# A change to a kernel

A Trainium2 kernel in Tile. Each change is traced through the code before it is run; then its result is given, and at the end why.

## The inputs

From the reference program:

~~~python
D_MODEL = 1024
BATCH = 1
SEQ = 1024
DEPTH = 2
CTX_LEN = 256
GRID_W = 64
BLOCK = 128
WINDOW = 128
RET_HEADS = 4
RET_DK = 128
RET_DV = 128
RET_W = RET_HEADS * RET_DV
HEAD_DIM = 64
WIN_Q_HEADS = 8
WIN_KV_HEADS = 2
AX_Q_HEADS = 8
AX_KV_HEADS = 2
WIN_W = WIN_Q_HEADS * HEAD_DIM
AX_W = AX_Q_HEADS * HEAD_DIM
ROPE_BASE = 10000.0
EPS = 1e-6
NEG = -1e30
IN_SIZES = (RET_HEADS * RET_DK, RET_HEADS * RET_DK, RET_W, RET_W,
            WIN_W, WIN_KV_HEADS * HEAD_DIM, WIN_KV_HEADS * HEAD_DIM, WIN_W,
            AX_W, AX_KV_HEADS * HEAD_DIM, AX_KV_HEADS * HEAD_DIM, AX_W,
            3 * D_MODEL)
IN_W = sum(IN_SIZES)
kernel_name = 'hybrid_retention_window_axial_dit_block'
_drawn_inputs = setup_inputs
def setup_inputs(seed: int = 0) -> dict:
    key = jax.random.key(seed)
    ks = jax.random.split(key, 20)
    f32 = jnp.float32
    nrm = lambda k, shp: jax.random.normal(k, shp, f32)
    base_decay = 1.0 - 2.0 ** (-5.0 - jnp.arange(RET_HEADS, dtype=f32))
    base_logit = jnp.log(base_decay / (1.0 - base_decay))
    return {
        'x': nrm(ks[0], (BATCH, SEQ, D_MODEL)),
        'c': nrm(ks[1], (BATCH, D_MODEL)),
        'ctx': nrm(ks[2], (BATCH, CTX_LEN, D_MODEL)),
        'c_ctx': nrm(ks[3], (D_MODEL,)),
        'norm_w': 1.0 + 0.02 * nrm(ks[4], (DEPTH, D_MODEL)),
        'w_mod': nrm(ks[5], (DEPTH, D_MODEL, 3 * D_MODEL)) * (0.5 * D_MODEL ** -0.5),
        'b_mod': 0.01 * nrm(ks[6], (DEPTH, 3 * D_MODEL)),
        'w_in': nrm(ks[7], (DEPTH, D_MODEL, IN_W)) * D_MODEL ** -0.5,
        'ret_decay_fwd': base_logit[None] + 0.05 * nrm(ks[8], (DEPTH, RET_HEADS)),
        'ret_decay_bwd': base_logit[None] + 0.05 * nrm(ks[9], (DEPTH, RET_HEADS)),
        'win_sink': 0.5 * nrm(ks[10], (DEPTH, WIN_Q_HEADS)),
        'ax_q_gain': 1.0 + 0.02 * nrm(ks[11], (DEPTH, HEAD_DIM)),
        'ax_k_gain': 1.0 + 0.02 * nrm(ks[12], (DEPTH, HEAD_DIM)),
        'w_proj_ret': nrm(ks[13], (DEPTH, RET_W, D_MODEL)) * RET_W ** -0.5,
        'w_proj_win': nrm(ks[14], (DEPTH, WIN_W, D_MODEL)) * WIN_W ** -0.5,
        'w_proj_ax': nrm(ks[15], (DEPTH, AX_W, D_MODEL)) * AX_W ** -0.5,
        'w_out': nrm(ks[16], (DEPTH, D_MODEL, D_MODEL)) * D_MODEL ** -0.5,
        'final_norm_w': 1.0 + 0.02 * nrm(ks[17], (D_MODEL,)),
    }
def setup_inputs(seed=0):
    import zlib
    import numpy as np
    out = dict(_drawn_inputs(seed))
    spreads = {}
    factors = {'norm_w': 8.0,
     'b_mod': 6.82,
     'win_sink': 8.0,
     'ax_q_gain': 8.0,
     'ax_k_gain': 8.0,
     'final_norm_w': 2.876}
    for name, (base, spread) in spreads.items():
        noise = np.random.default_rng([zlib.crc32(name.encode()), seed]).standard_normal(out[name].shape)
        drawn = base * np.exp(spread * noise) if base else spread * noise
        out[name] = __import__('jax').numpy.asarray(drawn.astype(out[name].dtype))
    for name, factor in factors.items():
        out[name] = (out[name] * factor).astype(out[name].dtype)
    return out
~~~

## The kernel

This version passes the check below. Parts that the changes do not touch are left out, as marked.

~~~python
from contextlib import ExitStack
import numpy as np
import concourse.bass as bass
import concourse.tile as tile
from concourse import mybir
F32 = mybir.dt.float32
F32R = mybir.dt.float32r
BF16 = mybir.dt.bfloat16
AF = mybir.ActivationFunctionType
ALU = mybir.AluOpType
AX = mybir.AxisListType
PSUM = bass.MemoryType.PSUM
D = 1024
S = 1024
L = 256
T = L + S
DEPTH = 2
KT = D // 128
CHUNKS = ((0, 256), (256, 512), (768, 512))
HD = 64
EPS = 1e-6
NEG = -1e30
LAG = 2
TAIL = 3
LEAD = 1.15
BESIDE = {(1, 256): 0.4, (1, 512): 1.0, (2, 256): 0.6, (2, 512): 2.2, "last": 2.0}
SWAP = [j ^ 1 for j in range(32)]
RQ, RK, RG, WQ, WK, WG, AQ, AK, AG, MG = 0, 4, 8, 12, 16, 17, 21, 25, 26, 30
NBLK = 54
C_ID, C_H128, C_SEL, C_MD, C_RM, C_JT, C_ONE, C_B64, C_CNT = 0, 128, 129, 130, 132, 136, 138, 139, 171
class Pool:
    def __init__(self, tc, name, side, **bufs):
        self.cm = tc.tile_pool(name=name, bufs=1, side=side, reuse_waits="tile")
        self.p = self.cm.__enter__()
        self.name = name
        self.bufs = bufs
        self.n = 0
        self.placed = {}
    def place(self, tag, cols, dtype=F32):
        self.placed[tag] = self.get(tag, cols, dtype)
    def get(self, tag, cols, dtype=F32):
        if tag in self.placed:
            return self.placed.pop(tag)
        self.n += 1
        return self.p.tile([128, cols], dtype, tag=tag, name=f"{self.name}_{tag}_{self.n}",
                           bufs=self.bufs.get(tag, 1))
    def close(self):
        self.cm.__exit__(None, None, None)
class Banks:
    def __init__(self, banks):
        self.b = banks
        self.i = 0
    def next(self):
        b = self.b[self.i % len(self.b)]
        self.i += 1
        return b
def interleave(main, side, lead=1.0):
# ... lines 58 to 61 left out
    i = j = 0
    while i < len(main) or j < len(side):
        if j >= len(side) or (i < len(main) and lead * a / tm <= b / tsd):
            a += main[i][0]
            main[i][1]()
# ... lines 67 to 71 left out
def mixed(*lists):
    out = []
    for li in lists:
        li = list(li)
        tot = sum(c for c, _ in li) or 1.0
        a = 0.0
        for c, f in li:
            out.append(((a + c / 2) / tot, len(out), c, f))
            a += c
    return [(c, f) for _, _, c, f in sorted(out, key=lambda x: x[:2])]
def run_all(steps):
    for _, f in steps:
        f()
def chunked(t):
    return t.rearrange("p (c i) -> p c i", i=128)
class Net:
    def __init__(self, ctx, tc, I, out):
        self.tc, self.nc, self.I, self.out = tc, tc.nc, I, out
        pp = ctx.enter_context(tc.tile_pool(name="pp", bufs=1, space=PSUM))
        dr = ctx.enter_context(tc.tile_pool(name="dr", bufs=1, space=bass.MemoryType.DRAM))
        self.bank = [pp.tile([128, 512], F32, name=f"bank{i}") for i in range(8)]
        self.gd = [dr.tile([4, 128, T], F32, name=f"gd{b}") for b in range(3)]
        self.vd = dr.tile([128, 10, 128], F32, name="vd")
        self.kd_ax = dr.tile([128, T], F32, name="kd_ax")
        self.rd = [dr.tile([8, 128], F32, name=f"rd{i}") for i in range(8)]
        self.xres = dr.tile([128, KT, T], F32, name="xres")
        self.thd = [dr.tile([128, T], F32, name=f"thd{b}") for b in range(24)]
        self.S = Pool(tc, "S", "left", raw=2, whi=8, wlo=8, t=6, g=2, s=6, e=2, w=2)
        ctx.callback(self.S.close)
        self.H = Pool(tc, "H", "left", h0=16, h1=16, h2=16)
        ctx.callback(self.H.close)
    def dma(self, out, in_):
        self.nc.sync.dma_start(out, in_)
    def tmp(self, n, dtype=F32):
        return self.S.get("t", 512, dtype)[:, :n]
    def small(self, n):
        return self.S.get("s", 24)[:, :n]
    def consts(self):
        nc, I = self.nc, self.I
        one = lambda name, cols, dt=F32: self.S.get(name, cols, dt)
        c = one("cst", C_CNT)
        self.dma(c, I["cst"])
        self.ident = c[:, C_ID:C_ID + 128]
        self.one128 = c[:, C_H128:C_H128 + 1].to_broadcast([128, 32])
        self.one1024 = c[:, C_SEL:C_SEL + 1].to_broadcast([128, 32])
        self.blk64 = c[:, C_B64:C_B64 + 32]
        self.selmod = c[:, C_MD:C_MD + 2]
        self.rowm = c[:, C_RM:C_RM + 4]
        self.one = c[:, C_ONE:C_ONE + 1].to_broadcast([128, 32])
        self.jt = c[:, C_JT:C_JT + 2]
        cb = one("cb", 512, BF16)
        self.identb = cb[:, 0:128]
        self.mask = cb[:, 128:512]
        nc.vector.tensor_copy(self.identb, self.ident)
        mk = self.tmp(384)
        self.dma(mk, I["mask"])
        nc.vector.tensor_copy(self.mask, mk)
        self.nh = one("nh", 8)
        nc.vector.memset(self.nh, -0.5)
        self.cpt = [one(f"cpt{i}", 68) for i in (0, 1)]
        for t in self.cpt:
            nc.vector.memset(t, 0.0)
        self.normw = one("normw", DEPTH * 8)
        self.dma(self.normw, I["normw"])
        self.bmod = one("bmod", DEPTH * 24)
        self.dma(self.bmod, I["bmod"])
        self.fw = one("fw", 8)
        self.dma(self.fw, I["fnw"])
        self.gain = one("gain", DEPTH * 4)
        for h in (0, 1):
            self.dma(self.gain[64 * h:64 * h + 64], I["gain"])
        self.sink = one("sink", DEPTH * 8)
        self.dma(self.sink, I["sink"].partition_broadcast(128))
        self.sink8 = one("sink8", DEPTH * 8)
        nc.vector.tensor_scalar(self.sink8, self.sink, 8.0, None, ALU.mult)
        self.mA = one("mA", DEPTH * 16)
        self.mB = one("mB", DEPTH * 16)
        self.mG = one("mG", DEPTH * 16)
        self.lg = one("lg", 16)
        self.kd = one("kd", 16)
        self.g128 = one("g128", 16)
    def decays(self):
        nc, I = self.nc, self.I
        a = self.small(16)
        self.dma(a, I["dec"].partition_broadcast(128))
        u, v, z, p = (self.small(16) for _ in range(4))
        ve = nc.vector
        ve.tensor_scalar(v, a, -1.0, None, ALU.mult)
        ve.tensor_tensor(v, v, a, ALU.max)
        nc.scalar.activation(u, v, AF.Exp, scale=-1.0)
        ve.tensor_scalar(z, u, 2.0, None, ALU.add)
        ve.reciprocal(z, z)
        ve.tensor_mul(z, z, u)
        ve.tensor_mul(v, z, z)
        ve.memset(p, 1.0 / 19)
        for k in range(8, -1, -1):
            ve.tensor_mul(p, p, v)
            ve.tensor_scalar(p, p, 1.0 / (2 * k + 1), None, ALU.add)
        ve.tensor_mul(p, p, z)
        ve.tensor_scalar(u, a, 0.0, None, ALU.min)
        ve.scalar_tensor_tensor(self.lg, p, -2.0, u, ALU.mult, ALU.add)
        nc.scalar.activation(self.g128, self.lg, AF.Exp, scale=128.0)
        for d in (0, 1):
            for l in range(DEPTH):
                o = (l * 2 + d) * 4
                ve.tensor_scalar(p[:, o:o + 4], self.lg[:, o:o + 4], self.jt[:, d:d + 1], None, ALU.mult)
        nc.scalar.activation(self.kd, p, AF.Exp)
        ve.tensor_scalar(self.kd, self.kd, 128.0 ** -0.5, None, ALU.mult)
    def mod_c(self, pool):
        nc = self.nc
        self.cs = pool.get("cs", KT * 32)
        c = self.small(2 * KT)
        th = self.small(2 * KT)
        self.dma(c, self.I["cv"])
        nc.scalar.activation(th, c, AF.Tanh, scale=0.5)
        nc.vector.tensor_scalar(th, th, 1.0, 0.5, ALU.add, ALU.mult)
        nc.vector.memset(self.cs, 0.0)
        nc.vector.tensor_tensor(self.cs.rearrange("p (k m) -> p k m", m=32)[:, :, 0:2],
                                th.rearrange("p (k m) -> p k m", m=2),
                                c.rearrange("p (k m) -> p k m", m=2), ALU.mult)
    def mod_piece(self, l, nch, pool, banks):
        nc = self.nc
        ps = banks.next()
        for q in range(4):
            w = pool.get("wm", 1024)
            self.dma(w, self.I["wmod"][l, nch, q])
            for k in (0, 1):
                kt = 2 * q + k
                g = kt % 4
                nc.tensor.matmul(ps[32 * g:32 * g + 32, :], self.cs[:, 32 * kt:32 * kt + 32],
                                 w[:, 512 * k:512 * k + 512], start=kt < 4, stop=kt >= 4,
                                 tile_position=(0, 32 * g))
        self.mod_out(l, nch, ps, banks)
    def mod_out(self, l, nch, ps, banks):
        nc = self.nc
        ms = self.tmp(512)
        nc.vector.tensor_copy(ms, ps)
        pt = banks.next()
        for j in range(4):
            nc.tensor.matmul(pt[:, 2 * j:2 * j + 2], ms[:, 128 * j:128 * j + 128], self.selmod,
                             start=True, stop=True)
        self.mod_add(l, nch, pt)
    def mod_add(self, l, nch, pt):
        nc = self.nc
        b0 = nch * 4
        part, k0 = b0 // 8, b0 % 8
        dst = (self.mB, self.mA, self.mG)[part][:, 16 * l + 2 * k0:16 * l + 2 * k0 + 8]
        dst3 = dst.rearrange("p (k s) -> p k s", s=2)
        bm = self.bmod[:, 24 * l + b0:24 * l + b0 + 4].unsqueeze(2).to_broadcast([128, 4, 2])
        nc.vector.tensor_tensor(dst3, pt[:, 0:8].rearrange("p (k s) -> p k s", s=2), bm, ALU.add)
        if part == 1:
            nw = self.normw[:, 8 * l + k0:8 * l + k0 + 4].unsqueeze(2).to_broadcast([128, 4, 2])
            nc.vector.scalar_tensor_tensor(dst3, dst3, 1.0, nw, ALU.add, ALU.mult)
        elif part == 2:
            nc.vector.tensor_scalar(dst, dst, 0.25, None, ALU.mult)
    def mod_gate(self, l, bank, banks, pool):
        nc = self.nc
        def part(nch, k0, o):
            ws = []
            for q in (0, 1):
                w = pool.get("wg", 512)
                self.dma(w.rearrange("p (k c) -> p k c", c=256),
                         self.I["wmod"][l, nch, k0 // 2 + q].rearrange("p (k c) -> p k c", c=512)[:, :, o:o + 256])
                ws += [w[:, 0:256], w[:, 256:512]]
            for g in range(4):
                kt = k0 + g
                nc.tensor.matmul(bank[32 * g:32 * g + 32, o:o + 256], self.cs[:, 32 * kt:32 * kt + 32], ws[g],
                                 start=kt < 4, stop=kt >= 4, tile_position=(0, 32 * g))
            if k0 and o:
                self.mod_out(l, nch, bank, banks)
        for nch in (4, 5):
            for o in (0, 256):
                for k0 in (0, 4):
                    yield 1.0, lambda nch=nch, k0=k0, o=o: part(nch, k0, o)
    def load_w(self, src, cols=1024):
        nc = self.nc
        hi, lo = [], []
        for o in range(0, cols, 512):
# ... lines 250 to 254 left out
            self.weng.tensor_tensor(lw, raw, h.bitcast(F32), ALU.subtract)
            hi.append(h)
            lo.append(lw)
        return hi, lo
    def proj_steps(self, banks, w, x, n, done, kts=KT):
        nc = self.nc
        ps = []
        def step(k):
            if k == 0:
                ps.append(banks.next())
            hi, lo = w
            xhi, xlo = self.h[x] if isinstance(x, int) else x
            o = 128 * (k % 4)
            a, b = hi[k // 4][:, o:o + 128], lo[k // 4][:, o:o + 128]
            nc.tensor.matmul(ps[0][:, :n], a, xhi[k], start=k == 0, stop=False)
            nc.tensor.matmul(ps[0][:, :n], a, xlo[k], start=False, stop=False)
            nc.tensor.matmul(ps[0][:, :n], b, xhi[k], start=False, stop=k == kts - 1)
            if k == kts - 1:
                done(ps[0])
        for k in range(kts):
            yield n / 800, lambda k=k: step(k)
    def unit(self, banks, w, c, done):
        return self.proj_steps(banks, w, c, CHUNKS[c][1], done)
    def blk(self, l, b):
        return self.load_w(self.I["win"][l, b])
    def v_unit(self, banks, ws, tt, done):
        nc = self.nc
        c = 0 if tt < 2 else 1 if tt < 6 else 2
        t0 = 128 * tt - CHUNKS[c][0]
        ps = []
        def step(k):
            if k == 0:
                ps.append(banks.next())
            hs, ls = self.h[c]
            w, o = ws[k // 4], 256 * (k % 2)
            hi, lo = w[0][k % 4 // 2][:, o:o + 256], w[1][k % 4 // 2][:, o:o + 256]
            xh, xl = hs[k][:, t0:t0 + 128], ls[k][:, t0:t0 + 128]
            nc.tensor.matmul(ps[0][:, :256], xh, hi, start=k == 0, stop=False)
            nc.tensor.matmul(ps[0][:, :256], xh, lo, start=False, stop=False)
            nc.tensor.matmul(ps[0][:, :256], xl, hi, start=False, stop=k == KT - 1)
            if k == KT - 1:
                done(ps[0])
        for k in range(KT):
            yield 0.33, lambda k=k: step(k)
    def col_sums(self, cp, mean, sq, n, start=True, stop=True):
        for g in range(4):
            self.nc.tensor.matmul(cp[32 * g:32 * g + 32, :n // 4], mean,
                                  sq.rearrange("p (b g i) -> p g b i", g=4, i=32)[:, g],
                                  start=start, stop=stop, tile_position=(0, 32 * g))
    def rstd(self, sums, n, t, parts=1):
        nc = self.nc
        m = n // 4
        nc.vector.transpose(t[:, :m], sums[:, :m])
        r = self.small(m // 32 * parts)
        view = t[:, :m].rearrange("p (b h i) -> p b h i", h=parts, i=32 // parts)[:, :, :, 0]
        nc.vector.tensor_scalar(r.rearrange("p (h b) -> p b h", h=parts), view, EPS, None, ALU.add)
        nc.gpsimd.tensor_tensor(r, r, self.nh[:, :m // 32 * parts], ALU.pow)
        return r
    def spread(self, bc, r, n):
        for b in range(n // 128):
            self.nc.tensor.matmul(bc[:, 128 * b:128 * b + 128], r[:, b:b + 1].to_broadcast([128, 128]),
                                  self.ident, start=True, stop=True)
    def broadcast(self, r, n, t, bank, parts=1):
        nb, p = n // 128, 128 // parts
        m = nb * parts
        self.nc.tensor.transpose(bank[0:m, 0:128], r, self.ident)
        self.nc.scalar.copy(t[0:m, 0:128], bank[0:m, 0:128])
        self.turn += 1
        d = self.rd[self.turn % len(self.rd)]
        self.dma(d[0:m], t[0:m, 0:128])
        for h in range(parts):
            self.dma(t[p * h:p * h + p, :n],
                     d[nb * h:nb * h + nb].rearrange("b i -> (b i)").partition_broadcast(p))
    def square(self, x, n):
        sq = self.tmp(n)
        self.nc.scalar.activation(sq, x, AF.Square)
        return sq
# ... lines 332 to 351 left out
    def retention(self, l, ctxq):
# ... lines 353 to 376 left out
        def tabs(d, s, n):
            if d == 0:
                return cos[:, s:s + n], sin[:, s:s + n]
            if s == 0:
                return cos[:, n - 1::-1], sin[:, n - 1::-1]
            hi = T - 1 - (s - L)
            return cos[:, hi:hi - n:-1], sin[:, hi:hi - n:-1]
        st = [dict() for _ in range(4)]
        cq = range(0 if ctxq else 1, 3)
        def rope(ps, outs, c):
            s, n = CHUNKS[c]
            sw = self.tmp(n)
            nc.vector.stream_shuffle(sw, ps[:, :n], SWAP)
            for d in (0, 1):
                cs, sn = tabs(d, s, n)
                o = outs[d][:, s:s + n]
                nc.vector.tensor_tensor(o, ps[:, :n], cs, ALU.mult)
                t2 = self.tmp(n)
                nc.gpsimd.tensor_tensor(t2, sw, sn, ALU.mult)
                eng = nc.gpsimd if d else nc.vector
                eng.tensor_tensor(o, o, t2, ALU.add)
        def v_pair(p):
            ws = []
            def load():
                ws.extend(self.first.pop(("v", q), None) or self.load_w(I["wv"][l, p, q]) for q in (0, 1))
            yield 0.0, load
            for tt in range(10):
                yield from self.v_unit(pu, ws, tt, lambda ps, tt=tt: nc.scalar.copy(vt[:, tt, :], ps[:, :256]))
        def block(h, b, cs, f):
            w = []
            yield 0.0, lambda: w.extend(self.first.pop(b + h, None) or self.blk(l, b + h))
            for c in cs:
                yield from self.unit(pu, w, c, lambda ps, c=c: f(ps, c))
        stages = []
        def fulls():
            stages.append(0)
            pool = P1 if len(stages) % 3 == 1 else P
            return [pool.get("full", T) for _ in range(2)]
        def k_proj(h):
            st[h]["k"] = fulls()
            return block(h, RK, range(3), lambda ps, c: rope(ps, st[h]["k"], c))
        def q_proj(h):
            st[h]["q"] = fulls()
            return block(h, RQ, cq, lambda ps, c: rope(ps, st[h]["q"], c))
        def g_proj(h):
            return block(h, RG, cq, lambda ps, c: st[h].__setitem__(("g", c), self.gate(ps, CHUNKS[c][1])))
        BW = (1, 0, 9, 8, 7, 6, 5, 4, 3, 2)
        def kv(h):
            live = []
            def keys(d, group):
                o = (l * 2 + d) * 4 + h
                k = st[h]["k"][d]
                n = 128 * len(group)
                ps = pk.next()
                for j, c in enumerate(group):
                    nc.tensor.transpose(ps[:, 128 * j:128 * j + 128], k[:, 128 * c:128 * c + 128], self.ident)
                kt = P.get("kt", 512)
                nc.scalar.activation(kt[:, :n], ps[:, :n], AF.Copy, scale=self.kd[:, o:o + 1])
                live.append(kt)
# ... lines 436 to 460 left out
        def heads(h):
# ... lines 462 to 503 left out
            def sums(c):
                n = CHUNKS[c][1]
                cp = pk.next()
                sq, u = live.pop(c)
                self.col_sums(cp, self.one128, sq, n)
                live[c] = (u, sq, self.rstd(cp, n, sq))
            def rows(c):
                u, t, r = live[c]
                self.broadcast(r, CHUNKS[c][1], t, pk.next())
            def final(c):
                s, n = CHUNKS[c]
                u, t, r = live.pop(c)
                nc.vector.tensor_tensor(u, u, t, ALU.mult)
                self.dma(self.gd[0][h, :, s:s + n], u)
# ... lines 518 to 531 left out
        k0, v0 = list(k_proj(0)), list(v_pair(0))
# ... lines 533 to 536 left out
        P = Pool(self.tc, f"retb{l}", "right", kt=2, qd=2, full=4, wg=2)
# ... lines 538 to 565 left out
    def gate(self, ps, n):
        nc = self.nc
        th = self.tmp(n)
        nc.scalar.activation(th, ps[:, :n], AF.Tanh, scale=0.5)
        sg = self.S.get("g", 512)[:, :n]
        nc.vector.scalar_tensor_tensor(sg, th, 1.0, ps[:, :n], ALU.add, ALU.mult)
        return sg
    def attention(self, l, ctxq, begin):
        nc, I = self.nc, self.I
        P = Pool(self.tc, f"att{l}", "right", X=2, x=2, P=3, Ph=LAG + 1, Pl=LAG + 1, th=2)
# ... lines 576 to 579 left out
        P.place("Pl", 512, F32R)
        Ys.append(P.get("Y1", 1024, F32R))
        Kd = [P.get(f"Kd{g}", T, F32R) for g in (0, 1)]
        V = P.get("V", 3840, F32R).rearrange("p (c b v) -> p c b v", b=6, v=64)
        Kl = [P.get(f"Kl{g}", T, F32R) for g in (0, 1)]
        Vf = V.rearrange("p c b v -> p c (b v)")
        cos, sin = P.get("cos", S), P.get("sin", S)
        pu, mx, psS, pv = (Banks(self.bank[i:i + 2]) for i in (0, 2, 4, 6))
        rows = (slice(0, 64), slice(64, 128))
        f32 = lambda t: t.bitcast(F32)
        self.weng = nc.gpsimd
        self.dma(cos, I["atab"][:, 0:S])
        self.dma(sin, I["atab"][:, S:2 * S])
        zero = self.S.get("t", 512)
        nc.vector.memset(zero, 0.0)
        for c0, m in ((0, 8), (8, 2)):
            z = zero[:, 0:64 * m].rearrange("p (c v) -> p c v", v=64)
            nc.vector.tensor_scalar(V[:, c0:c0 + m, 1], z, 1.0, None, ALU.add)
            nc.vector.tensor_copy(V[:, c0:c0 + m, 4], z)
        for g in (0, 1):
            other = rows[1 - g]
            p = 64 * (1 - g)
            for o, n in ((0, 512), (512, 512), (1024, 256)):
                nc.vector.tensor_copy(Kl[g][other, o:o + n], zero[other, 0:n])
                nc.vector.tensor_scalar(Kl[g][p:p + 4, o:o + n], zero[p:p + 4, 0:n], 1.0, None, ALU.add)
        for y in Ys:
            nc.vector.tensor_copy(y[:, 0:512], zero)
            nc.vector.tensor_copy(y[:, 512:1024], zero)
        def rope(ps, c, ax, gi, out):
            s, n = CHUNKS[c]
            src = ps[:, :n]
            sq = None
            if ax:
                sq = self.tmp(n)
# ... lines 614 to 617 left out
                src = xg
            elif not c:
                nc.scalar.copy(out, src)
            if c:
# ... lines 622 to 624 left out
                nc.vector.tensor_tensor(out, src, cos[:, p0:p0 + n], ALU.mult)
                nc.gpsimd.tensor_tensor(sw, sw, sin[:, p0:p0 + n], ALU.mult)
                nc.gpsimd.tensor_tensor(out, out, sw, ALU.add)
            return sq
        def norm_sums(sq, n):
            cp = mx.next()
            self.col_sums(cp, self.blk64, sq, n)
            return self.rstd(cp, n, sq, 2)
        def k_split(x, s, n):
            for g in (0, 1):
                a, b = rows[g], rows[1 - g]
                nc.scalar.copy(Kd[g][a, s:s + n], x[a])
                nc.vector.tensor_copy(Kd[g][b, s:s + n], x[a])
                eng = nc.gpsimd if g else nc.vector
                eng.tensor_tensor(Kl[g][a, s:s + n], x[a], f32(Kd[g][a, s:s + n]), ALU.subtract)
        def k_proj(ax, w):
            st = {}
            def proj(ps, c):
                x = self.tmp(CHUNKS[c][1])
                st[c] = [x, rope(ps, c, ax, 1, x)]
            def sums(c):
                st[c].append(norm_sums(st[c][1], CHUNKS[c][1]))
            def rows(c):
                x, t, r = st[c]
                self.broadcast(r, CHUNKS[c][1], t, mx.next(), 2)
            def fin(c):
                s, n = CHUNKS[c]
                x, t = st.pop(c)[:2]
                if ax:
                    nc.vector.tensor_tensor(x, x, t, ALU.mult)
                    self.dma(self.kd_ax[:, s:s + n], x)
                else:
                    k_split(x, s, n)
            for c in range(3):
                u = list(self.unit(pu, w, c, lambda ps, c=c: proj(ps, c)))
                if c > 1 and ax:
                    yield 0.1, lambda c=c: fin(c - 2)
                yield from u[:2]
                if c and ax:
                    yield 0.5, lambda c=c: sums(c - 1)
                yield from u[2:6]
                if c and ax:
                    yield 0.2, lambda c=c: rows(c - 1)
                yield from u[6:]
                if c and not ax:
                    yield 0.5, lambda c=c: fin(c - 1)
            if ax:
                yield 0.5, lambda: sums(2)
                yield 0.1, lambda: fin(1)
                yield 0.2, lambda: rows(2)
            yield 0.5, lambda: fin(2)
        def v_split(src, t0, m):
            s4 = src.rearrange("p (c b v) -> p c b v", c=m, v=64)
            h4, l4 = V[:, t0:t0 + m, 0:3:2, :], V[:, t0:t0 + m, 3:6:2, :]
            nc.scalar.copy(h4, s4)
            nc.vector.tensor_tensor(l4, s4, f32(h4), ALU.subtract)
        def v_stage():
            ws = []
            yield 0.0, lambda: ws.extend(self.load_w(I["wv"][l, 2, q]) for q in (0, 1))
            for tt in range(10):
                def f(ps, tt=tt):
                    v_split(ps[:, 0:128], tt, 1)
                    t = self.tmp(128)
                    nc.scalar.copy(t, ps[:, 128:256])
                    self.dma(self.vd[:, tt], t)
                yield from self.v_unit(pu, ws, tt, f)
        def swap_k():
            for s, n in ((0, 512), (512, 512), (1024, 256)):
                x = self.tmp(n)
                self.dma(x, self.kd_ax[:, s:s + n])
                k_split(x, s, n)
        def swap_v():
            for c0, m in ((0, 4), (4, 4), (8, 2)):
                t = self.tmp(128 * m)
                self.dma(t.rearrange("p (c v) -> p c v", v=128), self.vd[:, c0:c0 + m])
                v_split(t, c0, m)
        items = []
        for br in (1, 2):
            for t in range(4):
                for c in range(0 if ctxq else 1, 3):
                    items.append(dict(br=br, ax=br == 2, t=t, c=c, s=CHUNKS[c][0], n=CHUNKS[c][1], i=len(items)))
        first_ax = len(items) // 2
        wts = {}
        def weights(it, base):
            b = (base[1] if it["ax"] else base[0]) + it["t"]
            if b not in wts:
                wts[b] = self.blk(l, b)
            return wts[b]
        QB, GB = (WQ, AQ), (WG, AG)
        def q_stage(it):
            c, n, ax = it["c"], it["n"], it["ax"]
            def proj(ps):
                it["x"] = P.get("x", 512)[:, :n]
                it["sq"] = rope(ps, c, ax, 0, it["x"])
            w = weights(it, QB)
            yield from self.unit(pu, w, c, proj)
        def q_sums(it):
            if it["ax"]:
                it["qr"] = norm_sums(it["sq"], it["n"])
        def q_rows(it):
            if it["ax"]:
                self.broadcast(it.pop("qr"), it["n"], it["sq"], mx.next(), 2)
        def q_norm(it):
            if it["ax"]:
                nc.vector.tensor_tensor(it["x"], it["x"], it.pop("sq"), ALU.mult)
        def g_stage(it):
            w = weights(it, GB)
            return self.unit(pu, w, it["c"], lambda ps: it.__setitem__("g", self.gate(ps, it["n"])))
        def split(it):
            n = it["n"]
            x = it.pop("x")
            X = P.get("X", 1024, F32R)[:, 0:2 * n].rearrange("p (h i) -> p h i", i=n)
            Y = Ys[it["i"] % 2][:, 0:2 * n].rearrange("p (h i) -> p h i", i=n)
            it["X"], it["Y"] = X, Y
            for h in (0, 1):
                a, b = rows[h], rows[1 - h]
                nc.scalar.copy(X[a, h, :], x[a])
                eng = nc.vector if h else nc.gpsimd
                eng.tensor_tensor(X[b, h, :], x[a], f32(X[a, h, :]), ALU.subtract)
                nc.scalar.copy(Y[a, h, :], f32(X[a, h, :]))
            it["mt"] = self.small(24)
        def maxes(it, boundary=False):
            c, nq, win = it["c"], it["n"] // 128, not it["ax"]
            kc = {}
            def one(h, qt, i, k0, kn, b, b0, b1):
                mt = it["mt"].rearrange("p (h q x) -> p h q x", h=2, q=4)
                ps = mx.next()
                if boundary and i not in kc:
                    x = self.tmp(kn)
                    self.dma(x, self.kd_ax[:, k0:k0 + kn])
                    kc[i] = P.get("Ph", 512, F32R)
                    nc.scalar.copy(kc[i][:, :kn], x)
                a = rows[h] if boundary else slice(0, 128)
                rhs = kc[i][a, :kn] if boundary else Kd[h][:, k0:k0 + kn]
                ops = [(ps[:, :kn], it["X"][a, h, 128 * qt:128 * qt + 128], rhs)]
                if win and i:
                    if b0 < b:
                        ops.append((ps[:, 0:128], self.identb, self.mask[:, 256:384]))
                    if b1 > b:
                        ops.append((ps[:, kn - 128:kn], self.identb, self.mask[:, 0:128]))
                for x, op in enumerate(ops):
                    nc.tensor.matmul(*op, start=x == 0, stop=x == len(ops) - 1)
                nc.vector.reduce_max(mt[:, h, qt, i:i + 1], ps[:, :kn], AX.X)
            it["ns"] = 1 if c == 0 else 2 if win else 3
            for i in range(it["ns"]):
                for qt in range(nq):
                    b = b0 = b1 = 0
                    if c == 0:
                        k0, kn = 0, 256
                    elif not win:
                        k0, kn = ((0, 512), (512, 512), (1024, 256))[i]
                    elif i == 0:
                        k0, kn = 0, 256
                    else:
                        b = 4 * (c - 1) + qt
                        b0, b1 = max(b - 1, 0), min(b + 1, 7)
                        k0, kn = 256 + 128 * b0, 128 * (b1 - b0 + 1)
                    for h in (0, 1):
                        yield kn / 1000, lambda x=(h, qt, i, k0, kn, b, b0, b1): one(*x)
        def maxrows(it):
            ns, nq, t, win = it["ns"], it["n"] // 128, it["t"], not it["ax"]
            mt = it["mt"].rearrange("p (h q x) -> p h q x", h=2, q=4)[:, :, 0:nq, 0:ns]
            m = self.small(8).rearrange("p (h q) -> p h q", h=2)[:, :, 0:nq]
            nc.vector.reduce_max(m, mt, AX.X)
            cpt = self.cpt[it["i"] % 2]
            ps = mx.next()
            if win:
                o = 8 * l + 2 * t
                s8 = self.sink8[:, o:o + 2].unsqueeze(2).to_broadcast([128, 2, nq])
                nc.vector.tensor_tensor(m, m, s8, ALU.max)
            for h in (0, 1):
                v = cpt[:, 64 * (1 - h):64 * (1 - h) + nq]
                nc.vector.tensor_scalar(v.bitcast(F32R), m[:, h], -1.0, None, ALU.mult)
                if win:
                    nc.scalar.activation(it["mt"][:, nq * h:nq * h + nq], v, AF.Exp, scale=0.125,
                                         bias=self.sink[:, o + h:o + h + 1])
            it["w"] = self.S.get("w", 96)
            if win:
                pe = mx.next()
                nc.tensor.transpose(pe[0:2 * nq, 0:128], it["mt"][:, 0:2 * nq], self.ident)
                e = self.S.get("e", 128)
                nc.scalar.copy(e[0:2 * nq], pe[0:2 * nq, 0:128])
                for j in range(2 * nq):
                    self.dma(it["w"][4 * j:4 * j + 4, 64:96], e[j:j + 1].rearrange("p (g i) -> p g i", i=32))
            nc.tensor.transpose(ps[0:68, 0:128], cpt, self.ident)
            for h in (0, 1):
                a = slice(64 * (1 - h), 64 * (1 - h) + 4)
                nc.vector.tensor_tensor(chunked(it["Y"][a, h, :]),
                                        ps[a, 0:128].unsqueeze(1).to_broadcast([4, nq, 128]),
                                        self.rowm[a, 0:nq].unsqueeze(2).to_broadcast([4, nq, 128]), ALU.mult)
        def groups(it):
            c, n = it["c"], it["n"]
            if c == 0:
                return [[(h, kt, 0, 256, ()) for h in (0, 1)] for kt in (0, 1)]
            if it["ax"]:
                return [[(h, kt, 0, 512, ())] for kt in range(10) for h in (0, 1)]
            gs = [[(h, kt, 0, 512, ())] for kt in (0, 1) for h in (0, 1)]
            q0 = 4 * (c - 1)
            Mh, Ml = self.mask[:, 0:128], self.mask[:, 256:384]
            twos = []
            for b in range(max(q0 - 1, 0), min(q0 + 4, 7) + 1):
                lo, hi = max(b - 1, q0), min(b + 1, q0 + 3)
                if lo == hi:
                    if b < q0:
                        p = (2 + b, 0, 256, ((self.mask[:, 0:256], 0, 256),))
                    else:
                        p = (2 + b, 256, 256, ((self.mask[:, 128:384], 0, 256),))
                else:
                    ms = []
                    if lo == b - 1:
                        ms.append((Ml, 0, 128))
                    if hi == b + 1:
                        ms.append((Mh, 128 * (hi - lo), 128))
                    p = (2 + b, 128 * (lo - q0), 128 * (hi - lo + 1), tuple(ms))
                if p[2] == 256:
                    twos.append(p)
                else:
                    gs += [[(h,) + p] for h in (0, 1)]
            for p in twos:
                gs.append([(h,) + p for h in (0, 1)])
            return gs
        def main(it, after_scores=None):
            n, t, c, win = it["n"], it["t"], it["c"], not it["ax"]
            gs = groups(it)
            pvb = []
            started = [False, False]
            def scores(g):
                if not pvb:
                    pvb.extend([pv.next(), pv.next()])
                ps = psS.next()
                off = 0
                for (h, kt, q0, nq, ms) in g:
                    ksl = slice(128 * kt, 128 * kt + 128)
                    o = ps[:, off:off + nq]
                    kr = slice(0, 68) if h == 0 else slice(0, 128)
                    nc.tensor.matmul(o, Kd[h][:, ksl], it["X"][:, h, q0:q0 + nq], start=True, stop=False)
                    nc.tensor.matmul(o, Kl[h][kr, ksl], it["Y"][kr, h, q0:q0 + nq], start=False, stop=not ms)
                    for i, (m, mo, mn) in enumerate(ms):
                        nc.tensor.matmul(ps[:, off + mo:off + mo + mn], self.identb, m, start=False,
                                         stop=i == len(ms) - 1)
                    off += nq
                p, ph, pl = P.get("P", 512)[:, :off], P.get("Ph", 512, F32R)[:, :off], P.get("Pl", 512, F32R)[:, :off]
                nc.scalar.activation(p, ps[:, :off], AF.Exp, scale=0.125)
                nc.scalar.activation(ph, ps[:, :off], AF.Exp, scale=0.125)
                nc.vector.tensor_tensor(pl, p, f32(ph), ALU.subtract)
                return pl, ph
            def split_pieces(g, pp):
                off = 0
                for (h, kt, q0, nq, ms) in g:
                    yield h, kt, q0, nq, pp[1][:, off:off + nq], pp[0][:, off:off + nq]
                    off += nq
            def pv_mm(h, kt, q0, nq, x, lo=0, stop=False):
                nc.tensor.matmul(pvb[h][:, q0:q0 + nq], Vf[:, kt, 192 * lo + 64 * h:192 * lo + 64 * h + 128], x,
                                 start=not started[h], stop=stop)
                started[h] = True
            def values(g, pp):
                for h, kt, q0, nq, ph, pl in split_pieces(g, pp):
                    pv_mm(h, kt, q0, nq, ph)
                    pv_mm(h, kt, q0, nq, ph, 1)
                    pv_mm(h, kt, q0, nq, pl)
            tail = 1 if len(gs[-1]) == 2 else 2
            live = {}
            for i, g in enumerate(gs):
                def f(i=i, g=g):
                    live[i] = scores(g)
                    if i >= LAG:
                        values(gs[i - LAG], live.pop(i - LAG))
                yield sum(x[3] for x in g) / 512, f
            if after_scores:
                yield 0.0, after_scores
            def fin():
                for i in range(max(len(gs) - LAG, 0), len(gs) - tail):
                    values(gs[i], live.pop(i))
                ps = [x for i in range(len(gs) - tail, len(gs)) for x in split_pieces(gs[i], live[i])]
                for h, kt, q0, nq, ph, pl in ps:
                    pv_mm(h, kt, q0, nq, ph)
                    pv_mm(h, kt, q0, nq, ph, 1)
                for h, kt, q0, nq, ph, pl in ps:
                    pv_mm(h, kt, q0, nq, pl, stop=True)
                r, u, gate = self.tmp(n), self.tmp(n), it.pop("g")
                for h in (0, 1):
                    nc.vector.tensor_tensor(u[rows[h]], pvb[h][rows[h], :n], gate[rows[h]], ALU.mult)
                    a = slice(64 * (1 - h), 64 * (1 - h) + 32)
                    nc.vector.transpose(r[a, :n], pvb[h][a, :n])
                it["r"], it["u"] = r, u
            yield 0.5, fin
        def weigh(it):
            n, nb, r, w = it["n"], it["n"] // 32, it["r"], it["w"]
            if n < 512:
                nc.vector.memset(w[0:32, 16:32], 1.0)
            for h in (0, 1):
                a = slice(64 * (1 - h), 64 * (1 - h) + 32)
                nc.vector.tensor_copy(w[0:32, nb * h:nb * h + nb],
                                      r[a, :n].rearrange("p (b i) -> p b i", i=32)[:, :, 0])
            nc.vector.transpose(w[0:32, 32:64], w[0:32, 0:32])
            w2 = w[0:2 * nb, 32:64]
            if not it["ax"]:
                nc.vector.tensor_tensor(w2, w2, w[0:2 * nb, 64:96], ALU.add)
            nc.vector.reciprocal(w2, w2)
        def send(it):
            n, nb, r = it["n"], it["n"] // 32, it["r"]
            self.turn += 1
            d = self.rd[self.turn % len(self.rd)].rearrange("b i -> (b i)")
            self.dma(d[0:2 * n].rearrange("(r i) -> r i", i=32), it.pop("w")[0:2 * nb, 32:64])
            for h in (0, 1):
                self.dma(r[rows[h], :n], d[n * h:n * h + n].partition_broadcast(64))
        def output(it):
            n, u = it["n"], it.pop("u")
            nc.vector.tensor_tensor(u, u, it.pop("r"), ALU.mult)
            self.dma(self.gd[it["br"]][it["t"], :, it["s"]:it["s"] + n], u)
        N = len(items)
        wk = self.blk(l, WK)
        k = list(k_proj(False, wk))
        v = list(v_stage())
        run_all(k[:3])
# ... lines 940 to 949 left out
        split(items[0])
        ka, g0, q1 = list(k_proj(True, wk)), list(g_stage(items[0])), list(q_stage(items[1]))
        interleave(maxes(items[0]), ka[:-4] + g0[:1] + ka[-4:-2] + g0[1:])
        run_all(q1[:3])
# ... lines 954 to 957 left out
        maxrows(items[0])
        for i, it in enumerate(items):
            n1 = items[i + 1] if i + 1 < N else None
            n2 = items[i + 2] if i + 2 < N else None
            n3 = items[i + 3] if i + 3 < N else None
            if i == first_ax:
                swap_v()
            sd = []
            if n1:
# ... lines 967 to 971 left out
                if n2:
                    pr[8:8] = [(0.1, lambda: q_norm(n2))]
                    pr[1:1] = [(0.2, lambda: q_rows(n2))]
                rest = max(len(fill) - 7, 0)
                sd = mixed(maxes(n1, i + 1 == first_ax), pr + fill[:rest]) + [(0.3, lambda: maxrows(n1))] + fill[rest:]
            else:
                sd = list(self.beside(l, BESIDE["last"], pu, P))
            m = list(main(it, swap_k if i + 1 == first_ax else None))
            if i:
                m = m[:1] + [(0.5, lambda x=items[i - 1]: weigh(x))] + m[1:7] \
                    + [(0.2, lambda x=items[i - 1]: send(x))] + m[7:]
                if i > 1:
                    m[1:1] = [(0.1, lambda x=items[i - 2]: output(x))]
            if not n1:
                m += [(2.0, lambda: weigh(it)), (1.0, lambda: send(it)), (0.1, lambda: output(items[i - 1])),
                      (0.1, lambda: output(it))]
# ... lines 988 to 993 left out
    def merge_gate(self, l, banks, b, c, done, pool, tag):
        n = CHUNKS[c][1]
        def out(ps):
            th = pool.get(tag, 512)[:, :n]
            self.nc.scalar.activation(th, ps[:, :n], AF.Tanh, scale=0.5)
            done(th)
        return self.unit(banks, self.mgw[b], c, out)
    def gate_weights(self, l, b):
        if b < 24 and b not in self.mgw:
            self.mgw[b] = self.blk(l, MG + b)
    def begin_gates(self, l, ctxq):
        self.mgw = {}
        self.credit = 0.0
        self.todo = [(b, c) for b in range(24) for c in range(0 if ctxq else 1, 3)]
    def beside(self, l, units, banks, pool):
        self.credit += units
        while self.todo and self.credit >= CHUNKS[self.todo[0][1]][1] / 512:
            b, c = self.todo.pop(0)
            s, n = CHUNKS[c]
            self.credit -= n / 512
            yield 0.0, lambda b=b: self.gate_weights(l, b)
            w = self.todo and self.todo[0][0] != b
            steps = []
            def unit(k, b=b, c=c, s=s, n=n, steps=steps):
                if not steps:
                    steps.extend(self.merge_gate(l, banks, b, c, lambda th: self.nc.scalar.dma_start(
                        self.thd[b][:, s:s + n], th), pool, "th"))
                steps[k][1]()
            for k in range(KT):
                yield n / 800, lambda k=k, unit=unit: unit(k)
                if k == 1 and w:
                    yield 0.0, lambda b=b: self.gate_weights(l, b + 1)
    def merge(self, l, ctxq):
# ... lines 1027 to 1029 left out
        P = Pool(self.tc, f"mrg{l}", "right", G0=8, G1=8, G2=8)
        Y = {(d, c): P.get(f"Y{d}{c}", CHUNKS[c][1]) for d in range(8) for c in cs}
# ... lines 1032 to 1036 left out
        def gate(b, c):
            s, n = CHUNKS[c]
            if (b, c) not in self.todo:
                t = self.S.get("t" if c else "g", 512)[:, :n]
                self.dma(t, self.thd[b][:, s:s + n])
                ths[b, c] = t
                return
            self.gate_weights(l, b)
            run_all(self.merge_gate(l, pm, b, c, lambda th: ths.__setitem__((b, c), th), self.S,
                                    "t" if c else "g"))
        for c in cs:
            gate(0, c)
        for br in range(3):
            G = {}
            def p_done(ps, d, c):
                n = CHUNKS[c][1]
                y, z = Y[d, c], ths.pop((8 * br + d, c))
                if br == 0:
                    nc.vector.scalar_tensor_tensor(y, z, 1.0, ps[:, :n], ALU.add, ALU.mult)
                else:
                    nc.vector.scalar_tensor_tensor(z, z, 1.0, ps[:, :n], ALU.add, ALU.mult)
                    nc.gpsimd.tensor_tensor(y, z, y, ALU.add)
            for c in cs:
                s, n = CHUNKS[c]
# ... lines 1061 to 1089 left out
    def out_proj(self, l, ctxq):
        nc, I = self.nc, self.I
        P = Pool(self.tc, f"out{l}", "left")
# ... lines 1093 to 1096 left out
        if not last:
            PM = Pool(self.tc, f"mod{l}", "right", wm=4)
# ... lines 1099 to 1102 left out
        X = {c: [] for c in cs}
# ... lines 1104 to 1127 left out
        def sums(c, banks, part=(0, 1)):
            n = CHUNKS[c][1] // part[1]
            cp = banks.next()
            sq = sqs[c, part[0]]
            self.col_sums(cp, self.one1024, acc[c][:, part[0] * n:part[0] * n + n], n, stop=False)
            self.col_sums(cp, self.one1024, sq, n, start=False)
            sqs[c, part[0]] = self.rstd(cp, n, sq)
# ... lines 1135 to 1166 left out
        def ready(c, banks):
            if c == 2:
                sums(2, banks)
                norm(2, banks)
                P.close()
# ... lines 1172 to 1174 left out
    def run(self):
# ... lines 1176 to 1181 left out
        P = Pool(self.tc, "init", "right", wm=8)
        P.place("wm", 1024)
        X = {}
        def load_x(c):
            s, n = CHUNKS[c]
            X[c] = [self.H.get(f"h{c}", n) for _ in range(KT)]
            for k in range(KT):
                self.dma(X[c][k], I["x"][:, k, s:s + n])
        def stats(c, bank):
            n = CHUNKS[c][1]
            for k in range(KT):
                if k % 2:
                    sq = self.tmp(n)
                    nc.vector.tensor_tensor(sq, X[c][k], X[c][k], ALU.mult)
                else:
                    sq = self.square(X[c][k], n)
                self.col_sums(bank, self.one1024, sq, n, k == 0, k == KT - 1)
            return self.rstd(bank, n, sq)
        def ready(c, r, banks):
            bc = banks.next()
            self.spread(bc, r, CHUNKS[c][1])
            self.make_h(0, c, X[c], bc)
# ... lines 1204 to 1228 left out
def build(tc, I, out):
    with ExitStack() as ctx:
        net = Net(ctx, tc, I, out)
        net.run()
def host_arrays(inputs):
    f = lambda k: np.asarray(inputs[k])
    c32 = np.ascontiguousarray
    A = {}
# ... lines 1237 to 1284 left out
    mk = np.full((128, 384), NEG, f32)
# ... lines 1286 to 1316 left out
def kernel(**inputs):
# ... lines 1318 to 1321 left out
    I = {k[3:]: nc.dram_tensor(k, v.shape, mybir.dt.from_np(v.dtype), kind="ExternalInput").ap()
         for k, v in arrays.items()}
    out = nc.dram_tensor("out_0", (128, KT, S), F32, kind="ExternalOutput").ap()
# ... lines 1325 to 1330 left out
~~~

## The check

Each version is built for the chip and then run in the instruction-level simulator with its race detector on. The run must end, and the outputs must be finite and agree with the reference within bounds. A version can fail by a data race, a semaphore race, a deadlock, NaN or inf, wrong values, a read of memory that it has not written, or a refusal by the build. The simulator fills memory that was never written with NaN and refuses most reads of bytes that still belong to an earlier tile. Tile gives a tile its slot at its first write; tiles of one tag take their slots in the order in which the code first writes them, while other ready work may be reordered; a deadlock over slots is found when the kernel is built. The race detector takes semaphore waits and drains, with what follows from them, as order. Queue order serves between TensorE's matmuls and transposes, except in the row-tile case below; on another engine it does not order a compute instruction's write after an earlier compute instruction's read, whatever the distance. It also counts as data races, when nothing orders them, two engines on one PSUM bank and 32-partition quadrant, reads included; two matmuls from different row tiles of one tiling mode into one bank and quadrant; and two Pool instructions in which different Q7 cores both read or both write the same 16 partitions, the cores being counted from each operand's start partition. A wait on an engine's compute instruction covers its earlier compute instructions. Most reads of SBUF or PSUM bytes last written under another tensor's name are refused, padding included.

## Change 1, to the kernel above

~~~diff
--- before.py
+++ after.py
@@ -746,25 +746,30 @@
         def maxes(it, boundary=False):
             c, nq, win = it["c"], it["n"] // 128, not it["ax"]
             kc = {}
-            def one(h, qt, i, k0, kn, b, b0, b1):
+            def some(hs, qt, i, k0, kn, b, b0, b1):
                 mt = it["mt"].rearrange("p (h q x) -> p h q x", h=2, q=4)
-                ps = mx.next()
                 if boundary and i not in kc:
                     x = self.tmp(kn)
                     self.dma(x, self.kd_ax[:, k0:k0 + kn])
                     kc[i] = P.get("Ph", 512, F32R)
                     nc.scalar.copy(kc[i][:, :kn], x)
-                a = rows[h] if boundary else slice(0, 128)
-                rhs = kc[i][a, :kn] if boundary else Kd[h][:, k0:k0 + kn]
-                ops = [(ps[:, :kn], it["X"][a, h, 128 * qt:128 * qt + 128], rhs)]
+                masks = []
                 if win and i:
                     if b0 < b:
-                        ops.append((ps[:, 0:128], self.identb, self.mask[:, 256:384]))
+                        masks.append((0, self.mask[:, 256:384]))
                     if b1 > b:
-                        ops.append((ps[:, kn - 128:kn], self.identb, self.mask[:, 0:128]))
-                for x, op in enumerate(ops):
-                    nc.tensor.matmul(*op, start=x == 0, stop=x == len(ops) - 1)
-                nc.vector.reduce_max(mt[:, h, qt, i:i + 1], ps[:, :kn], AX.X)
+                        masks.append((kn - 128, self.mask[:, 0:128]))
+                pss = [mx.next() for h in hs]
+                for h, ps in zip(hs, pss):
+                    a = rows[h] if boundary else slice(0, 128)
+                    rhs = kc[i][a, :kn] if boundary else Kd[h][:, k0:k0 + kn]
+                    nc.tensor.matmul(ps[:, :kn], it["X"][a, h, 128 * qt:128 * qt + 128], rhs, start=True,
+                                     stop=not masks)
+                for ps in pss:
+                    for x, (o, m) in enumerate(masks):
+                        nc.tensor.matmul(ps[:, o:o + 128], self.identb, m, start=False, stop=x == len(masks) - 1)
+                for h, ps in zip(hs, pss):
+                    nc.vector.reduce_max(mt[:, h, qt, i:i + 1], ps[:, :kn], AX.X)
             it["ns"] = 1 if c == 0 else 2 if win else 3
             for i in range(it["ns"]):
                 for qt in range(nq):
@@ -779,8 +784,8 @@
                         b = 4 * (c - 1) + qt
                         b0, b1 = max(b - 1, 0), min(b + 1, 7)
                         k0, kn = 256 + 128 * b0, 128 * (b1 - b0 + 1)
-                    for h in (0, 1):
-                        yield kn / 1000, lambda x=(h, qt, i, k0, kn, b, b0, b1): one(*x)
+                    for hs in (((0, 1),) if win and i else ((0,), (1,))):
+                        yield len(hs) * kn / 1000, lambda x=(hs, qt, i, k0, kn, b, b0, b1): some(*x)
         def maxrows(it):
             ns, nq, t, win = it["ns"], it["n"] // 128, it["t"], not it["ax"]
             mt = it["mt"].rearrange("p (h q x) -> p h q x", h=2, q=4)[:, :, 0:nq, 0:ns]
@@ -820,15 +825,15 @@
                 return [[(h, kt, 0, 512, ())] for kt in range(10) for h in (0, 1)]
             gs = [[(h, kt, 0, 512, ())] for kt in (0, 1) for h in (0, 1)]
             q0 = 4 * (c - 1)
-            Mh, Ml = self.mask[:, 0:128], self.mask[:, 256:384]
+            Mh, Ml = (-1, 0, 1), (1, 0, -1)
             twos = []
             for b in range(max(q0 - 1, 0), min(q0 + 4, 7) + 1):
                 lo, hi = max(b - 1, q0), min(b + 1, q0 + 3)
                 if lo == hi:
                     if b < q0:
-                        p = (2 + b, 0, 256, ((self.mask[:, 0:256], 0, 256),))
+                        p = (2 + b, 0, 256, ((Mh, 0, 256),))
                     else:
-                        p = (2 + b, 256, 256, ((self.mask[:, 128:384], 0, 256),))
+                        p = (2 + b, 256, 256, (((1, -128, -1), 0, 256),))
                 else:
                     ms = []
                     if lo == b - 1:
@@ -852,21 +857,23 @@
                 if not pvb:
                     pvb.extend([pv.next(), pv.next()])
                 ps = psS.next()
-                off = 0
+                off, cut = 0, []
                 for (h, kt, q0, nq, ms) in g:
                     ksl = slice(128 * kt, 128 * kt + 128)
                     o = ps[:, off:off + nq]
                     kr = slice(0, 68) if h == 0 else slice(0, 128)
                     nc.tensor.matmul(o, Kd[h][:, ksl], it["X"][:, h, q0:q0 + nq], start=True, stop=False)
-                    nc.tensor.matmul(o, Kl[h][kr, ksl], it["Y"][kr, h, q0:q0 + nq], start=False, stop=not ms)
-                    for i, (m, mo, mn) in enumerate(ms):
-                        nc.tensor.matmul(ps[:, off + mo:off + mo + mn], self.identb, m, start=False,
-                                         stop=i == len(ms) - 1)
+                    nc.tensor.matmul(o, Kl[h][kr, ksl], it["Y"][kr, h, q0:q0 + nq], start=False, stop=True)
+                    cut += [(off + mo, mn, m) for m, mo, mn in ms]
                     off += nq
                 p, ph, pl = P.get("P", 512)[:, :off], P.get("Ph", 512, F32R)[:, :off], P.get("Pl", 512, F32R)[:, :off]
                 nc.scalar.activation(p, ps[:, :off], AF.Exp, scale=0.125)
                 nc.scalar.activation(ph, ps[:, :off], AF.Exp, scale=0.125)
                 nc.vector.tensor_tensor(pl, p, f32(ph), ALU.subtract)
+                for o, w, (step, base, chan) in cut:
+                    for t in (ph, pl):
+                        nc.gpsimd.affine_select(t[:, o:o + w], f32(t[:, o:o + w]), [[step, w]], ALU.is_ge, 0.0,
+                                                base=base, channel_multiplier=chan)
                 return pl, ph
             def split_pieces(g, pp):
                 off = 0
~~~

### Trace

1. The hunks, in order.
- `maxes`, `one` becomes `some`: it takes one or two heads, draws `pss` from `mx` (banks 2, 3), and issues the score matmuls, then the mask matmuls, then `reduce_max` into `mt`.
- `maxes` yield: both heads share one step when `win and i`.
- `groups`: `Mh`, `Ml` and the two edge masks become triples (step, base, channel multiplier).
- `scores`: the mask matmuls into `psS` (banks 4, 5) are removed and the second matmul gets `stop=True`. `cut` is collected, and `nc.gpsimd.affine_select` runs in place on `ph` and `pl` (tags Ph, Pl, F32R) after the Exp.

2. Do the paired heads in `some` share a bank?
- `mx = Banks(self.bank[2:4])`, and two calls of `next()` give two different banks.
- TensorE order is: start on A, start on B, masks on A, masks on B.
- The Trainium skill, "PSUM — Partial Sum Buffer", states that a first matmul clears the written-bits only in the bank holding its output. The start on B therefore leaves the bits of A set, and the mask matmuls still add.
- Indices for c=1: qt=0 gives b=0, b0=0, b1=1, kn=256 and one mask at column 128. qt=1 gives kn=384 and masks at 0 and 256.
- For c=2, qt=3: b=7, b0=6, b1=7, kn=256 and one mask at 0.
- `masks` is never empty when `win and i`, and every offset stays under kn.
- `boundary` holds only for an axial item, where `hs` has one head, so the 64-row tiles keep their old sequence.
- The whole step is traced in one call, so no other `mx.next()` falls between the writes and `reduce_max`. The row maxima are unchanged and still cover only the unmasked keys and the context keys.

3. The step list of `maxes` shrinks from 16 to 12 steps for a window item with c>0, at the same total cost. `mixed` and `interleave` (partly left out) place steps slightly differently. `maxrows` still follows the `mixed` list, so `mt` is complete before it is read.

4. Are the new `affine_select` operands legal and written?
- `ph` and `pl` are SBUF tiles on partitions 0 to 127, so GpSimd may touch them.
- Input and output start at the same partition, so each Q7 core keeps its own 16 partitions.
- `ph[:, :off]` is written by the second activation and `pl` by the subtract, both under the same tile names.
- The largest cut is a two-head group with off=256, mo=0, mn=256, ending at column 512.
- The write of `ph` after the VectorE read `f32(ph)`, and the later reads in `pv_mm`, are plain tile dependencies across engines that get waits.
- The Trainium skill does not say whether this instruction may write an F32R output. `X[b, h, :]` and `Kl` are already F32R outputs of GpSimd, which shows only that the engine can write the type. A refusal by the build remains a small open risk.

5. Is the mask geometry right? In `scores` the partition is the key p and the column is the query i. The kept set is base + chan·p + step·i ≥ 0.
- `Mh = (-1, 0, 1)` keeps p ≥ i. It is applied to query block b+1, whose keys lie one block earlier: distance 128 + i − p ≤ 128 exactly when p ≥ i. This fits a window of 128.
- `Ml = (1, 0, -1)` keeps i ≥ p, for query block b−1, and is the mirror case.
- Edge b < q0 with `Mh` over 256 columns: for i ≥ 128, p − i < 0, so the second block is wholly dropped.
- Edge `(1, -128, -1)`: i − 128 − p ≥ 0 drops the first block and keeps i' ≥ p in the second.
- The host mask values are left out. The geometry agrees with the window, so the finite values would be right.

6. What does the Exp now see in the masked places?
- Before the change the mask matmul added −1e30 in PSUM, so `AF.Exp` gave 0 there.
- Now PSUM holds q·k − m, where m is the negated row from `maxrows` brought in by `Kl`·`Y`.
- By step 2, m is the maximum over allowed keys (and `sink8`) only, so a masked key may exceed m.
- The Exp argument is 0.125·(s − m). It overflows fp32 above about 88.7.

7. How large are the window scores?
- `mod_add` forms `(scale + 1) * normw` with `norm_w` about 8.
- The scale part has standard deviation about 0.5·rms(silu(c)) ≈ 0.3, so rms h ≈ 8·1.05 ≈ 8.4. The shift adds about 0.3 in quadrature, which is negligible.
- `w_in` has variance 1/1024 over 1024 inputs, so q and k entries have standard deviation about 8.4.
- The window branch has no norm: `q_norm` and `norm_sums` run only when `ax`.
- The dot product over 64 dimensions has standard deviation 8·70 ≈ 560. After the factor 0.125 the logit has σ ≈ 70.
- An overflow needs a masked logit 88.7 above the allowed maximum, about 1.27σ.

8. How often does that happen?
- An interior query has 257 window keys and 256 context keys. The maximum of about 513 normals sits near 3.0σ with spread about 0.35σ.
- A masked key must reach about 4.3σ. The tail at 4.3 is 0.9e-5, and averaging over the spread of the maximum raises it to roughly 2e-5.
- For queries with |q| 15 % above the mean, σ ≈ 80 and the margin falls to 1.1σ, which raises the figure further.
- Masked entries per head and chunk, c=1: b=0 gives one triangle (8128), b=1 and b=2 give two each, b=3 gives one, and b=4 gives a full block of 16384 plus a triangle. The total is about 73,000.
- Over 2 chunks, 8 heads and 2 layers that is about 2.3 million entries.
- The expected number of overflows is about 50, so at least one is practically certain, already in layer 0.

9. Following one overflow through the code.
- `nc.scalar.activation(p, ..., AF.Exp, scale=0.125)` writes +inf, and `ph` gets +inf too.
- `tensor_tensor(pl, p, f32(ph), ALU.subtract)` gives inf − inf = NaN.
- `affine_select` then overwrites those places with 0.0 in `ph` and `pl`. `p` keeps its inf but is not read again.
- Overflow can occur only at masked places, since allowed ones have s − m ≤ 0 up to rounding. As a select, the instruction leaves `pv_mm` with finite operands, and the final output could be right.
- The inf and NaN still exist in SBUF on the way: ScalarE writes them, VectorE reads and produces them, and GpSimd reads them.
- The Trainium skill does not say whether the run stops at such an intermediate value. The check lists NaN or inf as a failure, and these values come from the printed lines on every schedule.

10. Remaining places.
- With `stop=True` on the second matmul, each head's group closes before the next start in a shared bank, which covers disjoint columns. Only bits are cleared and the data stays for the Exp.
- The removed matmuls carried only TensorE reads of constants.
- The Ph and Pl tiles of `scores` are still first written in code order and released by `pv_mm`, up to LAG groups later. The added GpSimd step waits only on earlier work, so no slot cycle forms.
- No space is added.

11. Weighing.
- First and near certain: inf from the unmasked Exp and NaN in `pl`, in the first window items with c>0 of layer 0.
- Possible but unsupported by any printed line: a refusal of `affine_select` with an F32R output, which would be met earlier.
- A pass needs the non-finite intermediates to be tolerated until `affine_select` zeroes them.
- The forecast is a failure by NaN or inf on the way.

Verdict before the run: it produces NaN or inf (chance of passing: 30 in 100).

### Result

The version produced NaN or inf.

~~~text
NonfiniteError: dt.float32@bank5_65_set:[[512, 128], [1, 384]]_acted has 1 nonfinite elements, 0.002034505208333333%
~~~

## Trying a fix

Steps 6 to 9 found it: one of the 128 by 384 results of `AF.Exp` read from `bank5`, a `psS` bank, overflowed before `affine_select` could drop it. The cut columns need an upper bound in PSUM, which GpSimd cannot reach, so VectorE must supply it.

~~~diff
--- before.py
+++ after.py
@@ -868,4 +868,6 @@
                     off += nq
                 p, ph, pl = P.get("P", 512)[:, :off], P.get("Ph", 512, F32R)[:, :off], P.get("Pl", 512, F32R)[:, :off]
+                for o, w, _ in cut:
+                    nc.vector.tensor_scalar(ps[:, o:o + w], ps[:, o:o + w], 600.0, None, ALU.min)
                 nc.scalar.activation(p, ps[:, :off], AF.Exp, scale=0.125)
                 nc.scalar.activation(ph, ps[:, :off], AF.Exp, scale=0.125)
~~~

A bound of 600 limits the Exp argument to 75, so `p`, `ph` and `pl` stay finite. Allowed scores lie near or below 0 and pass unchanged; every masked one lies in `cut` and is zeroed later. VectorE writes 4-byte words into PSUM between the closed matmuls and the Exp, with tile dependencies on both sides. No space is added. The remaining risk is a late fault around the selects, which this overflow may have hidden. Chance of passing: 87 in 100.

The patched version passed the check.

The pass confirms that bounded scores keep both Exps finite, and that the selects then give outputs within bounds; the patched version was not run on a chip. This cures the fault, and the masks of `scores` stay on GpSimd. It gives up the direct step from the matmuls to the Exp in groups with cut columns: VectorE now comes between. "VectorE must supply it" is too strong, since ScalarE also reads and writes PSUM. The forecast's late fault did not appear.

## Why change 1 failed

A non-finite activation result stops the run, even where later code would overwrite it; this rule comes from the message. Before the change, the mask matmuls added −1e30 in PSUM ahead of the Exp, so masked scores gave 0.

Likely only the checker objects: `affine_select` overwrites those places in `ph` and `pl` with 0.0 before `pv_mm`. That outcome, with the inf left in, is not run. If it holds, the bound of 600 changes no output and serves only to keep the intermediate values finite for the check.

The trace in hindsight. In step 10, the words that the removed matmuls "carried only TensorE reads of constants" are too narrow: they also wrote the −1e30 into `psS`, as step 6 says. Step 6 decided the case, and steps 7 and 8 sized it.

The runs settle two doubts. The build accepts `affine_select` with an F32R output (step 4), and the run stops at an intermediate non-finite value (step 9). It stops at the activation, so the NaN in `pl` is not shown, and the message does not name the layer.

Steps 2 and 5 rested on the left-out host mask and step 3 on `interleave`. The patched version keeps all four hunks of the change and passes, which agrees with them. The 2e-5 rate of step 8 stays an estimate.

To carry over. When a softmax mask moves from before the Exp to after it, check whether the subtracted maximum covers the masked keys. If it does not, compare the logit spread with the fp32 overflow point of about 88.7.
